# A change to a kernel

A Trainium2 kernel in Tile. Each change is traced through the code before it is run; then its result is given, and at the end why.

## The inputs

From the reference program:

~~~python
D_MODEL = 2048
BATCH = 1
SEQ = 256
DEPTH = 2
HEAD_DIM = 128
MIX_WIDTH = D_MODEL
ATTN_HEADS = (MIX_WIDTH // 2) // HEAD_DIM
ATTN_WIDTH = ATTN_HEADS * HEAD_DIM
GMLP_WIDTH = MIX_WIDTH - ATTN_WIDTH
GMLP_GROUPS = 8
GMLP_GROUP_DIM = GMLP_WIDTH // GMLP_GROUPS
CHUNK = 128
DILATED_BRANCHES = ((128, 1), (512, 4), (2048, 16))
ROPE_THETA = 10000.0
D_FF = 4 * D_MODEL
NORM_EPS = 1e-6
LN_EPS = 1e-5
IN_WIDTH = 3 * ATTN_WIDTH + 2 * GMLP_WIDTH
kernel_name = "hybrid_dilated_attn_gmlp_trunk"
_drawn_inputs = setup_inputs
def setup_inputs(seed: int = 0) -> dict:
    key = jax.random.key(seed)
    ks = jax.random.split(key, 13)
    f32 = jnp.float32
    nrm = lambda k, shape, s: jax.random.normal(k, shape, f32) * s
    return {
        "x": nrm(ks[0], (BATCH, SEQ, D_MODEL), 1.0),
        "norm1_g": 1.0 + nrm(ks[1], (DEPTH, D_MODEL), 0.02),
        "w_in": nrm(ks[2], (DEPTH, D_MODEL, IN_WIDTH), D_MODEL ** -0.5),
        "gmlp_ln_g": 1.0 + nrm(ks[3], (DEPTH, GMLP_GROUPS, GMLP_GROUP_DIM), 0.02),
        "gmlp_ln_b": nrm(ks[4], (DEPTH, GMLP_GROUPS, GMLP_GROUP_DIM), 0.02),
        "w_spatial": nrm(ks[5], (DEPTH, GMLP_GROUPS, CHUNK, CHUNK), CHUNK ** -0.5),
        "b_spatial": 1.0 + nrm(ks[6], (DEPTH, GMLP_GROUPS, CHUNK), 0.1),
        "w_out": nrm(ks[7], (DEPTH, MIX_WIDTH, D_MODEL), MIX_WIDTH ** -0.5),
        "norm2_g": 1.0 + nrm(ks[8], (DEPTH, D_MODEL), 0.02),
        "w_up": nrm(ks[9], (DEPTH, D_MODEL, D_FF), D_MODEL ** -0.5),
        "w_down": nrm(ks[10], (DEPTH, D_FF, D_MODEL), D_FF ** -0.5),
        "final_g": 1.0 + nrm(ks[11], (D_MODEL,), 0.02),
    }
def setup_inputs(seed=0):
    import zlib
    import numpy as np
    out = dict(_drawn_inputs(seed))
    spreads = {}
    factors = {'norm1_g': 3.218, 'gmlp_ln_g': 7.991, 'gmlp_ln_b': 8.0, 'final_g': 8.41, 'norm2_g': 8.0}
    for name, (base, spread) in spreads.items():
        noise = np.random.default_rng([zlib.crc32(name.encode()), seed]).standard_normal(out[name].shape)
        drawn = base * np.exp(spread * noise) if base else spread * noise
        out[name] = __import__('jax').numpy.asarray(drawn.astype(out[name].dtype))
    for name, factor in factors.items():
        out[name] = (out[name] * factor).astype(out[name].dtype)
    return out
~~~

## The kernel

This version passes the check below.

~~~python
import math
from contextlib import ExitStack
import concourse.bass as bass
import concourse.tile as tile
from concourse import mybir
from concourse._compat import with_exitstack
F32 = mybir.dt.float32
F32R = mybir.dt.float32r
I32 = mybir.dt.int32
AF = mybir.ActivationFunctionType
OP = mybir.AluOpType
AX = mybir.AxisListType
P = 128
D = 2048
S = 256
DEPTH = 2
KC = D // P
NH = 8
AW = NH * P
INW = 5 * AW
DFF = 4 * D
NORM_EPS = 1e-6
LN_EPS = 1e-5
SCALE = P ** -0.5
GC0 = math.sqrt(2.0 / math.pi)
GC1 = GC0 * 0.044715
MAGIC = float(0x5F3759DF)
BRANCHES = ((128, 1), (512, 4), (2048, 16))
NEG = -1.0e30
RAW_BUFS = 3
SUB_BUFS = 5
AHEAD_DMA = 2
AHEAD_SUB = 3
BUDGET = 1.2
def constants():
    import numpy as np
    half = P // 2
    inv = (10000.0 ** (-np.arange(half, dtype=np.float64) / half)).astype(np.float32)
    ang = (np.arange(S, dtype=np.float32)[:, None] * inv[None, :]).astype(np.float64)
    cos, sin = np.cos(ang).T, np.sin(ang).T
    cos = np.concatenate([cos, cos], 0)
    sin = np.concatenate([-sin, sin], 0)
    d = P + np.arange(P)[:, None] - np.arange(2 * P)[None, :]
    n = np.zeros(d.shape)
    for window, dilation in BRANCHES:
        n += (d >= 0) & (d <= window) & (d % dilation == 0)
    mask = np.where(n > 0, np.log(np.maximum(n, 1)), NEG)
    tri = np.triu(np.ones((P, P)))
    return np.concatenate([cos, sin, mask, tri, np.eye(P)], 1).astype(np.float32)
@with_exitstack
def trunk(ctx: ExitStack, tc: tile.TileContext, xT, consts, gains, w_in, b_sp, w_sp, w_out, w_up, w_down, out):
    nc = tc.nc
    ctx.enter_context(tc.manual_schedule())
    cp = ctx.enter_context(tc.tile_pool(name="cp", bufs=1))
    wp = ctx.enter_context(tc.tile_pool(name="wp", bufs=1))
    tp = ctx.enter_context(tc.tile_pool(name="tp", bufs=1))
    pacc = ctx.enter_context(tc.tile_pool(name="pacc", bufs=4, space=bass.MemoryType.PSUM))
    paux = ctx.enter_context(tc.tile_pool(name="paux", bufs=4, space=bass.MemoryType.PSUM))
    vec, act, pe = nc.vector, nc.scalar, nc.tensor
    def t32(name, shape, bufs=1, tag=None):
        return tp.tile([P, *shape], F32, name=name, tag=tag or name, bufs=bufs)
    def acc_bank():
        return pacc.tile([P, 512], F32, name="acc", tag="acc")
    def aux_bank():
        return paux.tile([P, 512], F32, name="aux", tag="aux")
    class WTile:
        def __init__(self, src, kc, n):
            self.src, self.kc, self.n = src, kc, n
            self.raw = None
            self.hi, self.lo = [None, None], [None, None]
        def load(self):
            self.raw = wp.tile([P, self.kc, self.n], F32, name="raw", tag="raw", bufs=RAW_BUFS)
            h = self.kc // 2
            for i in range(2):
                nc.sync.dma_start(
                    self.raw[:, i * h:(i + 1) * h, :],
                    self.src[i * h * P:(i + 1) * h * P, :].rearrange("(k p) n -> p k n", p=P),
                ) if self.first else None
            if not self.first:
                nc.sync.dma_start(self.raw, self.src.rearrange("(k p) n -> p k n", p=P))
        first = False
        def split(self, i):
            h = self.kc // 2
            r = self.raw[:, i * h:(i + 1) * h, :]
            hi = wp.tile([P, h, self.n], F32R, name="hi", tag="hi", bufs=SUB_BUFS)
            lo = wp.tile([P, h, self.n], F32R, name="lo", tag="lo", bufs=SUB_BUFS)
            act.activation(hi, r, AF.Copy)
            vec.tensor_tensor(lo, r, hi.bitcast(F32), op=OP.subtract)
            self.hi[i], self.lo[i] = hi, lo
    con = cp.tile([P, 1024], F32, name="con")
    cols = cp.tile([P, (2 * DEPTH + 1) * KC + 2 * DEPTH * NH], F32, name="cols")
    g_all = cols[:, 0:(2 * DEPTH + 1) * KC].rearrange("p (a b) -> p a b", b=KC)
    lnb = cols[:, (2 * DEPTH + 1) * KC:].rearrange("p (a b c) -> p a b c", a=DEPTH, b=2)
    cos, sin = con[:, 0:256], con[:, 256:512]
    mask, tri, ident = con[:, 512:768], con[:, 768:896], con[:, 896:1024]
    ones = cp.tile([P, P], F32, name="ones")
    x = cp.tile([P, KC, S], F32, name="x")
    hs = cp.tile([P, KC, 2, S], F32R, name="hs")
    queue = []
    now = [0]
    def later(delay, cost, fn):
        queue.append((now[0] + delay, cost, fn))
    def run_queue(budget):
        while queue and queue[0][0] <= now[0] and budget > 0:
            _, cost, fn = queue.pop(0)
            budget -= cost
            fn()
    def flush():
        while queue:
            _, _, fn = queue.pop(0)
            fn()
    class Norm:
        def __init__(self, g):
            self.g = g
            self.acc = None
        def chunks(self, c, n=2, last=False):
            for j in range(c, c + n):
                if last:
                    vec.tensor_scalar(x[:, j, :], x[:, j, :], g_all[:, self.g, j:j + 1], None, op0=OP.mult)
                    continue
                act.activation(hs[:, j, 0, :], x[:, j, :], AF.Copy, scale=g_all[:, self.g, j:j + 1])
                vec.scalar_tensor_tensor(hs[:, j, 1, :], x[:, j, :], g_all[:, self.g, j:j + 1],
                                         hs[:, j, 0, :].bitcast(F32), op0=OP.mult, op1=OP.subtract)
        def square(self, c):
            if self.acc is None:
                self.acc = t32("nacc", [2, S])
                act.activation(self.acc, x[:, c:c + 2, :], AF.Square)
            else:
                sq = t32("nsq", [2, S])
                act.activation(sq, x[:, c:c + 2, :], AF.Square)
                vec.tensor_tensor(self.acc, self.acc, sq, op=OP.add)
        def factor(self):
            ps = aux_bank()
            for tt in range(2):
                for j in range(2):
                    pe.matmul(ps[:, tt:tt + 1], lhsT=self.acc[:, j, tt * P:(tt + 1) * P], rhs=ones[:, 0:1],
                              start=(tt == 0 and j == 0), stop=(j == 1), skip_group_check=True)
            self.r = t32("nr", [2])
            rsqrt(self.r, ps[:, 0:2], 1.0 / D, NORM_EPS, 2)
            self.diag = t32("ndiag", [2, P])
            for tt in range(2):
                vec.tensor_scalar(self.diag[:, tt, :], ident, self.r[:, tt:tt + 1], None, op0=OP.mult)
        def spread(self):
            self.ps = aux_bank()
            pe.matmul(self.ps[:, 0:S], lhsT=ones, rhs=self.diag.rearrange("p a b -> p (a b)"), start=True, stop=True)
            self.R = t32("nR", [S])
            act.activation(self.R, self.ps[:, 0:S], AF.Copy)
    def rsqrt(y, src, scale, eps, n):
        v = t32("rv", [n], tag=f"rv{n}")
        t = t32("rt", [n], tag=f"rt{n}")
        vec.tensor_scalar(v, src, scale, eps, op0=OP.mult, op1=OP.add)
        vec.tensor_scalar(t.bitcast(I32), v.bitcast(I32), 1, None, op0=OP.logical_shift_right)
        vec.tensor_scalar(y.bitcast(I32), t.bitcast(I32), -1.0, MAGIC, op0=OP.mult, op1=OP.add)
        for _ in range(3):
            vec.tensor_tensor(t, v, y, op=OP.mult)
            vec.tensor_tensor(t, t, y, op=OP.mult)
            vec.tensor_scalar(t, t, -0.5, 1.5, op0=OP.mult, op1=OP.add)
            vec.tensor_tensor(y, y, t, op=OP.mult)
    steps = []
    def transposed(w, rows0, nk, col0, ncols, moving, after):
        for c in range(0, ncols, 256):
            bank = [None]
            nt = nk // 8
            for kt in range(nt):
                wt = WTile(w[rows0 + kt * 8 * P:rows0 + (kt + 1) * 8 * P, col0 + c:col0 + c + 256], 8, 256)
                for i in range(2):
                    def mm(wt=wt, i=i, kt=kt, bank=bank):
                        if kt == 0 and i == 0:
                            bank[0] = acc_bank()
                        ps = bank[0]
                        for cb in range(2):
                            for k in range(4):
                                kk = kt * 8 + i * 4 + k
                                o = ps[:, cb * S:(cb + 1) * S]
                                hi = wt.hi[i][:, k, cb * P:(cb + 1) * P]
                                lo = wt.lo[i][:, k, cb * P:(cb + 1) * P]
                                xh, xl = moving(kk)
                                end = kk == nk - 1
                                pe.matmul(o, lhsT=hi, rhs=xh, start=(kk == 0 and cb == 0), stop=False,
                                          skip_group_check=True)
                                pe.matmul(o, lhsT=hi, rhs=xl, start=False, stop=False, skip_group_check=True)
                                pe.matmul(o, lhsT=lo, rhs=xh, start=False, stop=end, skip_group_check=True)
                    done = kt == nt - 1 and i == 1
                    steps.append((wt, i, mm, (lambda c=c, bank=bank: after(c, bank[0])) if done else None))
    def natural(w, col0, ncols, after):
        for c in range(0, ncols, 512):
            bank = [None, None]
            for kt in range(4):
                wt = WTile(w[kt * 4 * P:(kt + 1) * 4 * P, col0 + c:col0 + c + 512], 4, 512)
                for i in range(2):
                    def mm(wt=wt, i=i, kt=kt, bank=bank):
                        if kt == 0 and i == 0:
                            bank[:] = [acc_bank(), acc_bank()]
                        for k in range(2):
                            kk = kt * 4 + i * 2 + k
                            for tt in range(2):
                                xh = hs[:, kk, 0, tt * P:(tt + 1) * P]
                                xl = hs[:, kk, 1, tt * P:(tt + 1) * P]
                                hi, lo = wt.hi[i][:, k, :], wt.lo[i][:, k, :]
                                pe.matmul(bank[tt], lhsT=xh, rhs=hi, start=(kk == 0), stop=False)
                                pe.matmul(bank[tt], lhsT=xh, rhs=lo, start=False, stop=False)
                                pe.matmul(bank[tt], lhsT=xl, rhs=hi, start=False, stop=(kk == KC - 1))
                    done = kt == 3 and i == 1
                    steps.append((wt, i, mm, (lambda c=c, bank=bank: after(c, bank)) if done else None))
    def mark(fn):
        steps.append((None, 0, fn, None))
    def from_hs(k):
        return hs[:, k, 0, :], hs[:, k, 1, :]
    def from_tiles(tiles, n):
        return lambda k: (tiles[k // n][0][:, k % n, 0, :], tiles[k // n][0][:, k % n, 1, :])
    def new_half(cell):
        cell[0] = tp.tile([P, NH, 2, S], F32R, name="half", tag="half", bufs=2)
    def gelu(z, y, shape):
        u = t32("gu", shape, tag="tmpA", bufs=2)
        act.activation(u, z, AF.Square)
        vec.tensor_scalar(u, u, GC1, GC0, op0=OP.mult, op1=OP.add)
        vec.tensor_tensor(u, u, z, op=OP.mult)
        act.activation(u, u, AF.Tanh)
        vec.tensor_scalar(u, u, 0.5, 0.5, op0=OP.mult, op1=OP.add)
        vec.tensor_tensor(y, u, z, op=OP.mult)
    def update(norm, c, ps, final, last):
        vec.tensor_tensor(x[:, c:c + 2, :], x[:, c:c + 2, :], ps.rearrange("p (a b) -> p a b", a=2), op=OP.add)
        if final:
            if last:
                norm.square(c)
                norm.chunks(c, last=True)
            else:
                norm.chunks(c)
                norm.square(c)
    def layer(l, n1, n2, n3, last):
        par = {}
        def start():
            sb = t32("spb", [NH, P])
            nc.gpsimd.dma_start(sb, bass.AP(tensor=b_sp.tensor, offset=b_sp.offset + l * AW,
                                            ap=[[0, P], [P, NH], [1, P]]))
            ws = tp.tile([P, NH, P], F32, name="wsp", tag="wsp", bufs=1)
            nc.gpsimd.dma_start(ws, w_sp[l])
            par["spb"], par["wsp"] = sb, ws
            nc.gpsimd.tensor_tensor(ws, ws, tri[:, None, :].to_broadcast([P, NH, P]), op=OP.mult)
            par["vt"] = t32("vt", [2, AW])
            par["y"] = t32("gy", [2, AW])
        def shift():
            for i in range(2):
                ps = aux_bank()
                pe.matmul(ps, lhsT=ones, rhs=par["wsp"][:, 4 * i:4 * i + 4, :].rearrange("p a b -> p (a b)"),
                          start=True, stop=True)
                for g in range(4 * i, 4 * i + 4):
                    sb = par["spb"][:, g, :]
                    vec.scalar_tensor_tensor(sb, ps[:, (g - 4 * i) * P:(g - 4 * i + 1) * P], lnb[:, l, 1, g:g + 1], sb,
                                             op0=OP.mult, op1=OP.add)
        mark(start)
        mix_a, mix_g = [None], [None]
        qk = {}
        def after_v(c, bank):
            for tt in range(2):
                act.activation(par["vt"][:, tt, c:c + 512], bank[tt], AF.Copy, scale=n1.r[:, tt:tt + 1])
        def rope():
            n1.factor()
        def rope2():
            n1.spread()
            n1.cos, n1.sin = t32("cosR", [S]), t32("sinR", [S])
            vec.tensor_tensor(n1.cos, cos, n1.ps[:, 0:S], op=OP.mult)
            vec.tensor_tensor(n1.sin, sin, n1.ps[:, 0:S], op=OP.mult)
        def after_qk(name, j, ps):
            v3 = ps.rearrange("p (a b) -> p a b", a=2)
            sw = t32("sw", [2, S], bufs=1, tag="tmpB")
            h = P // 2
            act.activation(sw[0:h], v3[h:P], AF.Copy)
            act.activation(sw[h:P], v3[0:h], AF.Copy)
            o = t32(name, [2, S], bufs=2)
            vec.tensor_tensor(o, v3, n1.cos[:, None, :].to_broadcast([P, 2, S]), op=OP.mult)
            vec.tensor_tensor(sw, sw, n1.sin[:, None, :].to_broadcast([P, 2, S]), op=OP.mult)
            vec.tensor_tensor(o, o, sw, op=OP.add)
            qk[name] = o
            if name == "q":
                q, k = qk["q"], qk["k"]
                later(2, 3.0, lambda: scores(j, q, k))
        def scores(j, q, k):
            s1, s0 = aux_bank(), aux_bank()
            for h in range(2):
                pe.matmul(s1[:, h * S:(h + 1) * S], lhsT=q[:, h, P:S], rhs=k[:, h, :], start=(h == 0), stop=True,
                          skip_group_check=True)
            for h in range(2):
                pe.matmul(s0[:, h * P:(h + 1) * P], lhsT=q[:, h, 0:P], rhs=k[:, h, 0:P], start=(h == 0), stop=True,
                          skip_group_check=True)
            p1, p0 = t32("p1", [2, S], bufs=1), t32("p0", [2, P], bufs=1)
            m = t32("mx", [2, 2])
            den = t32("den", [2, 2])
            for n, (s, p, w) in enumerate(((s1, p1, S), (s0, p0, P))):
                vec.scalar_tensor_tensor(p, s[:, 0:2 * w].rearrange("p (a b) -> p a b", a=2), SCALE,
                                         mask[:, None, 2 * P - w:].to_broadcast([P, 2, w]), op0=OP.mult, op1=OP.add)
                vec.tensor_reduce(m[:, n, :], p, axis=AX.X, op=OP.max, negate=True)
                for h in range(2):
                    act.activation(p[:, h, :], p[:, h, :], AF.Exp, bias=m[:, n, h:h + 1],
                                   accum_out=den[:, n, h:h + 1])
            later(1, 1.5, lambda: normalise(j, p1, p0, den))
        def normalise(j, p1, p0, den):
            vec.reciprocal(den, den)
            for n, p in enumerate((p1, p0)):
                for h in range(2):
                    vec.tensor_scalar(p[:, h, :], p[:, h, :], den[:, n, h:h + 1], None, op0=OP.mult)
            later(1, 0.5, lambda: turn(j, p1, p0))
        def turn(j, p1, p0):
            pts = []
            for h in range(2):
                ps = aux_bank()
                for n, src in enumerate((p0[:, h, :], p1[:, h, 0:P], p1[:, h, P:S])):
                    pe.transpose(ps[:, n * P:(n + 1) * P], src, ident)
                pt = t32("pt", [3 * P], bufs=2)
                act.activation(pt, ps[:, 0:3 * P], AF.Copy)
                pts.append(pt)
            later(1, 1.0, lambda: values(j, pts))
        def values(j, pts):
            ps = aux_bank()
            vt = par["vt"]
            for h in range(2):
                c = (2 * j + h) * P
                pe.matmul(ps[:, h * S:(h + 1) * S], lhsT=vt[:, 0, c:c + P], rhs=pts[h][:, 0:S], start=(h == 0),
                          stop=False, skip_group_check=True)
                pe.matmul(ps[:, h * S + P:(h + 1) * S], lhsT=vt[:, 1, c:c + P], rhs=pts[h][:, S:3 * P], start=False,
                          stop=True, skip_group_check=True)
            if mix_a[0] is None:
                new_half(mix_a)
            to_half(mix_a[0], 2 * j, ps.rearrange("p (a b) -> p a b", a=2))
        def to_half(t, c, src):
            act.activation(t[:, c:c + 2, 0, :], src, AF.Copy)
            vec.tensor_tensor(t[:, c:c + 2, 1, :], src, t[:, c:c + 2, 0, :].bitcast(F32), op=OP.subtract)
        def after_gv(c, bank):
            for tt in range(2):
                z = t32("gz", [512], tag="tmpB", bufs=1)
                act.activation(z, bank[tt], AF.Copy, scale=n1.r[:, tt:tt + 1])
                gelu(z, par["y"][:, tt, c:c + 512], [512])
            later(1, 1.5, lambda c=c: stats(c))
        def stats(c):
            if "mv" not in par:
                par["mv"] = t32("mv", [2, 2 * NH])
            for tt in range(2):
                for g in range(c // P, c // P + 4):
                    st = t32("bst", [6], bufs=2)
                    vec.bn_stats(st, par["y"][:, tt, g * P:(g + 1) * P])
                    mv2 = t32("bmv", [2], bufs=2)
                    vec.bn_aggr(mv2, st)
                    n = tt * NH + g
                    vec.tensor_copy(par["mv"][:, :, n:n + 1], mv2[:, :, None])
            if c:
                later(1, 1.5, layer_norm)
        def layer_norm():
            rs = t32("lrs", [2 * NH])
            rsqrt(rs, par["mv"][:, 1, :], 1.0, LN_EPS, 2 * NH)
            par["rs"] = rs
            for tt in range(2):
                later(0, 1.5, lambda tt=tt: layer_norm2(tt, 0))
                later(0, 1.5, lambda tt=tt: layer_norm2(tt, 1))
            for j in range(4):
                later(1, 0.7, lambda j=j: spatial(j))
        def layer_norm2(tt, half):
            y, rs, mv = par["y"], par["rs"], par["mv"]
            for g in range(half * 4, half * 4 + 4):
                n = tt * NH + g
                yg = y[:, tt, g * P:(g + 1) * P]
                vec.tensor_scalar(yg, yg, mv[:, 0, n:n + 1], rs[:, n:n + 1], op0=OP.subtract, op1=OP.mult)
        def spatial(j):
            ps = aux_bank()
            for h in range(2):
                g = 2 * j + h
                for c in range(2):
                    pe.matmul(ps[:, (2 * h + c) * P:(2 * h + c + 1) * P], lhsT=par["y"][:, c, g * P:(g + 1) * P],
                              rhs=par["wsp"][:, g, :], start=(h == 0 and c == 0), stop=True, skip_group_check=True)
            if "sp" not in par:
                par["sp"] = t32("sp", [NH, S], tag="vt")
            for h in range(2):
                g = 2 * j + h
                vec.scalar_tensor_tensor(par["sp"][:, g, :].rearrange("p (a b) -> p a b", a=2),
                                         ps[:, h * S:(h + 1) * S].rearrange("p (a b) -> p a b", a=2),
                                         lnb[:, l, 0, g:g + 1],
                                         par["spb"][:, g, None, :].to_broadcast([P, 2, P]),
                                         op0=OP.mult, op1=OP.add)
        def after_gu(c, ps):
            z = t32("uz", [2, S], tag="tmpB", bufs=1)
            vec.tensor_tensor(z, ps.rearrange("p (a b) -> p a b", a=2), n1.R[:, None, :].to_broadcast([P, 2, S]),
                              op=OP.mult)
            u = t32("ug", [2, S], tag="ug", bufs=2)
            gelu(z, u, [2, S])
            later(0, 1.5, lambda: gate(c // P, u))
        def gate(g, u):
            vec.tensor_tensor(u, u, par["sp"][:, g:g + 2, :], op=OP.mult)
            if mix_g[0] is None:
                new_half(mix_g)
            to_half(mix_g[0], g, u)
        base = len(steps)
        natural(w_in[l], 2 * AW, AW, after_v)
        hook(base + 1, n1.factor)
        hook(base + 4, rope2)
        hook(base + 6, shift)
        for j in range(4):
            transposed(w_in[l], 0, KC, AW + j * 256, 256, from_hs, lambda c, ps, j=j: after_qk("k", j, ps))
            transposed(w_in[l], 0, KC, j * 256, 256, from_hs, lambda c, ps, j=j: after_qk("q", j, ps))
        natural(w_in[l], 4 * AW, AW, after_gv)
        transposed(w_in[l], 0, KC, 3 * AW, AW, from_hs, after_gu)
        mark(flush)
        both = from_tiles([mix_a, mix_g], NH)
        transposed(w_out[l], 0, KC, 0, D, both, lambda c, ps: update(n2, c // P, ps, True, False))
        hid = [[None] for _ in range(8)]
        def after_up(e):
            def f(c, ps):
                if hid[e][0] is None:
                    new_half(hid[e])
                z = t32("mz", [2, S], tag="tmpA", bufs=2)
                vec.tensor_tensor(z, ps.rearrange("p (a b) -> p a b", a=2), n2.R[:, None, :].to_broadcast([P, 2, S]),
                                  op=OP.mult)
                vec.scalar_tensor_tensor(z, z, 0.0, z, op0=OP.max, op1=OP.mult)
                to_half(hid[e][0], c // P, z)
            return f
        base = len(steps)
        for e in range(9):
            if e < 8:
                transposed(w_up[l], 0, KC, e * 1024, 1024, from_hs, after_up(e))
            if e:
                transposed(w_down[l], (e - 1) * 1024, 8, 0, D, from_tiles([hid[e - 1]], NH),
                           lambda c, ps, e=e: update(n3, c // P, ps, e == 8, last))
        hook(base + 1, n2.factor)
        hook(base + 2, n2.spread)
    hooks = {}
    def hook(i, fn):
        hooks.setdefault(i, []).append(fn)
    norms = [Norm(i) for i in range(2 * DEPTH + 1)]
    for l in range(DEPTH):
        layer(l, norms[2 * l], norms[2 * l + 1], norms[2 * l + 2], l == DEPTH - 1)
    subs = [(wt, i) for wt, i, _, _ in steps if wt is not None]
    tiles = [wt for wt, i in subs if i == 0]
    loaded, split = [0], [0]
    def load_to(n):
        while loaded[0] < min(n, len(tiles)):
            tiles[loaded[0]].load()
            loaded[0] += 1
    def split_to(n):
        while split[0] < min(n, len(subs)):
            wt, i = subs[split[0]]
            wt.split(i)
            split[0] += 1
    tiles[0].first = True
    xv = xT.rearrange("(k p) t -> p k t", p=P)
    nc.scalar.dma_start(cols, gains)
    nc.scalar.dma_start(x[:, 0:2, :], xv[:, 0:2, :])
    load_to(1)
    nc.scalar.dma_start(x[:, 2:4, :], xv[:, 2:4, :])
    for c in range(4, KC, 4):
        nc.scalar.dma_start(x[:, c:c + 4, :], xv[:, c:c + 4, :])
    nc.gpsimd.dma_start(con, consts)
    vec.memset(ones, 1.0)
    norms[0].chunks(0, 2)
    split_to(1)
    norms[0].chunks(2, 2)
    for c in range(4, KC, 2):
        norms[0].chunks(c, 2)
        if c == 6:
            load_to(2)
            split_to(2)
    for c in range(0, KC, 2):
        norms[0].square(c)
    done = 0
    for n, (wt, i, mm, after) in enumerate(steps):
        now[0] = done
        if wt is None:
            mm()
        else:
            load_to((done + 1) // 2 + 1 + AHEAD_DMA)
            split_to(done + 1 + AHEAD_SUB)
            mm()
            done += 1
            if after is not None:
                after()
        for fn in hooks.get(n, []):
            fn()
        run_queue(BUDGET)
    flush()
    n = norms[-1]
    n.factor()
    n.spread()
    ov = out.rearrange("(k p) t -> p k t", p=P)
    for c in range(0, KC, 2):
        vec.tensor_tensor(x[:, c:c + 2, :], x[:, c:c + 2, :], n.R[:, None, :].to_broadcast([P, 2, S]), op=OP.mult)
        if c % 4 == 2:
            nc.sync.dma_start(ov[:, c - 2:c + 2, :], x[:, c - 2:c + 2, :])
def kernel(x, norm1_g, w_in, gmlp_ln_g, gmlp_ln_b, w_spatial, b_spatial, w_out, norm2_g, w_up, w_down, final_g):
    import numpy as np
    import concourse.bacc as bacc
    from concourse.bass_utils import run_bass_kernel_spmd
    a = {k: np.asarray(v) for k, v in locals().items() if k not in ("np", "bacc", "run_bass_kernel_spmd")}
    gains = np.stack([v for l in range(DEPTH) for v in (a["norm1_g"][l], a["norm2_g"][l])] + [a["final_g"]])
    norm = np.stack([a["gmlp_ln_g"], a["gmlp_ln_b"]], 1)
    arrays = {
        "xT": a["x"][0].T,
        "consts": constants(),
        "gains": np.concatenate([gains.reshape(-1, P).T, norm.reshape(-1, P).T], 1),
        "w_in": a["w_in"],
        "b_sp": a["b_spatial"],
        "w_sp": a["w_spatial"].transpose(0, 3, 1, 2),
        "w_out": a["w_out"],
        "w_up": a["w_up"],
        "w_down": a["w_down"],
    }
    arrays = {f"in_{k}": np.ascontiguousarray(v) for k, v in arrays.items()}
    nc = bacc.Bacc("TRN2", target_bir_lowering=False, num_devices=1)
    args = [nc.dram_tensor(k, v.shape, mybir.dt.from_np(v.dtype), kind="ExternalInput").ap() for k, v in arrays.items()]
    args.append(nc.dram_tensor("out", (D, S), F32, kind="ExternalOutput").ap())
    with tile.TileContext(nc) as tc:
        trunk(tc, *args)
    r = run_bass_kernel_spmd(nc, [arrays], core_ids=[0])
    return np.ascontiguousarray(r.results[0]["out"].T)[None]
~~~

## The check

Each version is built for the chip and then run in the instruction-level simulator with its race detector on. The run must end, and the outputs must be finite and agree with the reference within bounds. A version can fail by a data race, a semaphore race, a deadlock, NaN or inf, wrong values, a read of memory that it has not written, or a refusal by the build. The simulator fills memory that was never written with NaN and refuses most reads of bytes that still belong to an earlier tile. Tile gives a tile its slot at its first write; tiles of one tag take their slots in the order in which the code first writes them, while other ready work may be reordered; a deadlock over slots is found when the kernel is built.

## Change 1, to the kernel above

~~~diff
--- before.py
+++ after.py
@@ -54,13 +54,13 @@
     cp = ctx.enter_context(tc.tile_pool(name="cp", bufs=1))
     wp = ctx.enter_context(tc.tile_pool(name="wp", bufs=1))
     tp = ctx.enter_context(tc.tile_pool(name="tp", bufs=1))
-    pacc = ctx.enter_context(tc.tile_pool(name="pacc", bufs=4, space=bass.MemoryType.PSUM))
+    pacc = ctx.enter_context(tc.tile_pool(name="pacc", bufs=2, space=bass.MemoryType.PSUM))
     paux = ctx.enter_context(tc.tile_pool(name="paux", bufs=4, space=bass.MemoryType.PSUM))
     vec, act, pe = nc.vector, nc.scalar, nc.tensor
     def t32(name, shape, bufs=1, tag=None):
         return tp.tile([P, *shape], F32, name=name, tag=tag or name, bufs=bufs)
-    def acc_bank():
-        return pacc.tile([P, 512], F32, name="acc", tag="acc")
+    def acc_banks():
+        return pacc.tile([P, 2, 512], F32, name="acc", tag="acc")
     def aux_bank():
         return paux.tile([P, 512], F32, name="aux", tag="aux")
     class WTile:
@@ -96,53 +96,62 @@
     ones = cp.tile([P, P], F32, name="ones")
     x = cp.tile([P, KC, S], F32, name="x")
     hs = cp.tile([P, KC, 2, S], F32R, name="hs")
-    queue = []
+    queue, due = [], []
     now = [0]
     def later(delay, cost, fn):
         queue.append((now[0] + delay, cost, fn))
+    def soon(delay, fn):
+        due.append((now[0] + delay, fn))
     def run_queue(budget):
+        for item in [i for i in due if i[0] <= now[0]]:
+            due.remove(item)
+            item[1]()
         while queue and queue[0][0] <= now[0] and budget > 0:
             _, cost, fn = queue.pop(0)
             budget -= cost
             fn()
+    def run_until(done):
+        while not done():
+            queue.pop(0)[2]()
     def flush():
-        while queue:
-            _, _, fn = queue.pop(0)
-            fn()
+        while due:
+            due.pop(0)[1]()
+        run_until(lambda: not queue)
     class Norm:
         def __init__(self, g):
             self.g = g
-            self.acc = None
-        def chunks(self, c, n=2, last=False):
+            self.acc = []
+        def chunks(self, c, n=2):
             for j in range(c, c + n):
-                if last:
-                    vec.tensor_scalar(x[:, j, :], x[:, j, :], g_all[:, self.g, j:j + 1], None, op0=OP.mult)
-                    continue
                 act.activation(hs[:, j, 0, :], x[:, j, :], AF.Copy, scale=g_all[:, self.g, j:j + 1])
                 vec.scalar_tensor_tensor(hs[:, j, 1, :], x[:, j, :], g_all[:, self.g, j:j + 1],
                                          hs[:, j, 0, :].bitcast(F32), op0=OP.mult, op1=OP.subtract)
-        def square(self, c):
-            if self.acc is None:
-                self.acc = t32("nacc", [2, S])
-                act.activation(self.acc, x[:, c:c + 2, :], AF.Square)
+        def square(self, c, alone=False):
+            sq = t32("nsq", [2, S], tag="cross", bufs=2) if self.acc else t32("nacc", [2, S])
+            act.activation(sq, x[:, c:c + 2, :], AF.Square)
+            if not self.acc or alone:
+                self.acc.append(sq)
             else:
-                sq = t32("nsq", [2, S])
-                act.activation(sq, x[:, c:c + 2, :], AF.Square)
-                vec.tensor_tensor(self.acc, self.acc, sq, op=OP.add)
+                vec.tensor_tensor(self.acc[0], self.acc[0], sq, op=OP.add)
         def factor(self):
             ps = aux_bank()
             for tt in range(2):
-                for j in range(2):
-                    pe.matmul(ps[:, tt:tt + 1], lhsT=self.acc[:, j, tt * P:(tt + 1) * P], rhs=ones[:, 0:1],
-                              start=(tt == 0 and j == 0), stop=(j == 1), skip_group_check=True)
+                n = 0
+                for a in self.acc:
+                    for j in range(2):
+                        n += 1
+                        pe.matmul(ps[:, tt:tt + 1], lhsT=a[:, j, tt * P:(tt + 1) * P], rhs=ones[:, 0:1],
+                                  start=(tt == 0 and n == 1), stop=(n == 2 * len(self.acc)), skip_group_check=True)
             self.r = t32("nr", [2])
             rsqrt(self.r, ps[:, 0:2], 1.0 / D, NORM_EPS, 2)
             self.diag = t32("ndiag", [2, P])
             for tt in range(2):
                 vec.tensor_scalar(self.diag[:, tt, :], ident, self.r[:, tt:tt + 1], None, op0=OP.mult)
-        def spread(self):
+        def spread(self, copy=True):
             self.ps = aux_bank()
             pe.matmul(self.ps[:, 0:S], lhsT=ones, rhs=self.diag.rearrange("p a b -> p (a b)"), start=True, stop=True)
+            if not copy:
+                return
             self.R = t32("nR", [S])
             act.activation(self.R, self.ps[:, 0:S], AF.Copy)
     def rsqrt(y, src, scale, eps, n):
@@ -152,81 +161,85 @@
         vec.tensor_scalar(t.bitcast(I32), v.bitcast(I32), 1, None, op0=OP.logical_shift_right)
         vec.tensor_scalar(y.bitcast(I32), t.bitcast(I32), -1.0, MAGIC, op0=OP.mult, op1=OP.add)
         for _ in range(3):
-            vec.tensor_tensor(t, v, y, op=OP.mult)
-            vec.tensor_tensor(t, t, y, op=OP.mult)
-            vec.tensor_scalar(t, t, -0.5, 1.5, op0=OP.mult, op1=OP.add)
-            vec.tensor_tensor(y, y, t, op=OP.mult)
+            vec.scalar_tensor_tensor(t, y, -0.5, y, op0=OP.mult, op1=OP.mult)
+            vec.tensor_tensor(t, t, v, op=OP.mult)
+            vec.scalar_tensor_tensor(y, t, 1.5, y, op0=OP.add, op1=OP.mult)
     steps = []
-    def transposed(w, rows0, nk, col0, ncols, moving, after):
-        for c in range(0, ncols, 256):
-            bank = [None]
-            nt = nk // 8
-            for kt in range(nt):
-                wt = WTile(w[rows0 + kt * 8 * P:rows0 + (kt + 1) * 8 * P, col0 + c:col0 + c + 256], 8, 256)
-                for i in range(2):
-                    def mm(wt=wt, i=i, kt=kt, bank=bank):
-                        if kt == 0 and i == 0:
-                            bank[0] = acc_bank()
-                        ps = bank[0]
-                        for cb in range(2):
-                            for k in range(4):
-                                kk = kt * 8 + i * 4 + k
-                                o = ps[:, cb * S:(cb + 1) * S]
-                                hi = wt.hi[i][:, k, cb * P:(cb + 1) * P]
-                                lo = wt.lo[i][:, k, cb * P:(cb + 1) * P]
-                                xh, xl = moving(kk)
-                                end = kk == nk - 1
-                                pe.matmul(o, lhsT=hi, rhs=xh, start=(kk == 0 and cb == 0), stop=False,
-                                          skip_group_check=True)
-                                pe.matmul(o, lhsT=hi, rhs=xl, start=False, stop=False, skip_group_check=True)
-                                pe.matmul(o, lhsT=lo, rhs=xh, start=False, stop=end, skip_group_check=True)
-                    done = kt == nt - 1 and i == 1
-                    steps.append((wt, i, mm, (lambda c=c, bank=bank: after(c, bank[0])) if done else None))
+    def transposed(w, rows0, nk, col0, ncols, moving, after, pairs=0):
+        nt = nk // 8
+        order = [(c, kt) for c in range(0, ncols, 256) for kt in range(nt)]
+        for n in range(pairs):
+            order[4 * n + 1], order[4 * n + 2] = order[4 * n + 2], order[4 * n + 1]
+        accs = {}
+        for c, kt in order:
+            wt = WTile(w[rows0 + kt * 8 * P:rows0 + (kt + 1) * 8 * P, col0 + c:col0 + c + 256], 8, 256)
+            for i in range(2):
+                def mm(wt=wt, i=i, kt=kt, c=c):
+                    if kt == 0 and i == 0:
+                        accs[c] = acc_banks()
+                    for cb in range(2):
+                        ps = accs[c][:, cb, :]
+                        for k in range(4):
+                            kk = kt * 8 + i * 4 + k
+                            xs = moving(kk)
+                            pe.matmul(ps, lhsT=wt.hi[i][:, k, cb * P:(cb + 1) * P], rhs=xs.rearrange("p a b -> p (a b)"),
+                                      start=(kk == 0), stop=False, skip_group_check=True)
+                            pe.matmul(ps[:, S:], lhsT=wt.lo[i][:, k, cb * P:(cb + 1) * P], rhs=xs[:, 0, :],
+                                      start=False, stop=(kk == nk - 1), skip_group_check=True)
+                done = kt == nt - 1 and i == 1
+                steps.append((wt, i, mm, (lambda c=c: after(c, accs[c])) if done else None))
     def natural(w, col0, ncols, after):
         for c in range(0, ncols, 512):
-            bank = [None, None]
+            acc = [None]
             for kt in range(4):
                 wt = WTile(w[kt * 4 * P:(kt + 1) * 4 * P, col0 + c:col0 + c + 512], 4, 512)
                 for i in range(2):
-                    def mm(wt=wt, i=i, kt=kt, bank=bank):
+                    def mm(wt=wt, i=i, kt=kt, acc=acc):
                         if kt == 0 and i == 0:
-                            bank[:] = [acc_bank(), acc_bank()]
+                            acc[0] = acc_banks()
                         for k in range(2):
                             kk = kt * 4 + i * 2 + k
                             for tt in range(2):
                                 xh = hs[:, kk, 0, tt * P:(tt + 1) * P]
                                 xl = hs[:, kk, 1, tt * P:(tt + 1) * P]
                                 hi, lo = wt.hi[i][:, k, :], wt.lo[i][:, k, :]
-                                pe.matmul(bank[tt], lhsT=xh, rhs=hi, start=(kk == 0), stop=False)
-                                pe.matmul(bank[tt], lhsT=xh, rhs=lo, start=False, stop=False)
-                                pe.matmul(bank[tt], lhsT=xl, rhs=hi, start=False, stop=(kk == KC - 1))
+                                ps = acc[0][:, tt, :]
+                                pe.matmul(ps, lhsT=xh, rhs=hi, start=(kk == 0), stop=False)
+                                pe.matmul(ps, lhsT=xh, rhs=lo, start=False, stop=False)
+                                pe.matmul(ps, lhsT=xl, rhs=hi, start=False, stop=(kk == KC - 1))
                     done = kt == 3 and i == 1
-                    steps.append((wt, i, mm, (lambda c=c, bank=bank: after(c, bank)) if done else None))
+                    steps.append((wt, i, mm, (lambda c=c, acc=acc: after(c, acc[0])) if done else None))
     def mark(fn):
         steps.append((None, 0, fn, None))
     def from_hs(k):
-        return hs[:, k, 0, :], hs[:, k, 1, :]
+        return hs[:, k, :, :]
     def from_tiles(tiles, n):
-        return lambda k: (tiles[k // n][0][:, k % n, 0, :], tiles[k // n][0][:, k % n, 1, :])
+        return lambda k: tiles[k // n][0][:, k % n, :, :]
     def new_half(cell):
         cell[0] = tp.tile([P, NH, 2, S], F32R, name="half", tag="half", bufs=2)
-    def gelu(z, y, shape):
-        u = t32("gu", shape, tag="tmpA", bufs=2)
+    def gelu(z, u, then):
         act.activation(u, z, AF.Square)
-        vec.tensor_scalar(u, u, GC1, GC0, op0=OP.mult, op1=OP.add)
-        vec.tensor_tensor(u, u, z, op=OP.mult)
-        act.activation(u, u, AF.Tanh)
-        vec.tensor_scalar(u, u, 0.5, 0.5, op0=OP.mult, op1=OP.add)
-        vec.tensor_tensor(y, u, z, op=OP.mult)
+        def inner():
+            vec.scalar_tensor_tensor(u, u, GC0 / (4 * GC1), z, op0=OP.add, op1=OP.mult)
+            act.activation(u, u, AF.Tanh, scale=8 * GC1)
+            soon(1, outer)
+        def outer():
+            then(u, z)
+        soon(1, inner)
+    def joined(z, ps, scale=1.0):
+        cross = t32("cross", [2, S], bufs=2)
+        act.activation(cross, ps[:, :, S:], AF.Copy, scale=scale)
+        if scale == 1.0:
+            vec.tensor_tensor(z, cross, ps[:, :, 0:S], op=OP.add)
+        else:
+            vec.scalar_tensor_tensor(z, ps[:, :, 0:S], scale, cross, op0=OP.mult, op1=OP.add)
     def update(norm, c, ps, final, last):
-        vec.tensor_tensor(x[:, c:c + 2, :], x[:, c:c + 2, :], ps.rearrange("p (a b) -> p a b", a=2), op=OP.add)
+        vec.tensor_tensor(x[:, c:c + 2, :], x[:, c:c + 2, :], ps[:, :, 0:S], op=OP.add)
+        vec.tensor_tensor(x[:, c:c + 2, :], x[:, c:c + 2, :], ps[:, :, S:], op=OP.add)
         if final:
-            if last:
-                norm.square(c)
-                norm.chunks(c, last=True)
-            else:
+            if not last:
                 norm.chunks(c)
-                norm.square(c)
+            norm.square(c, last and c == KC - 2)
     def layer(l, n1, n2, n3, last):
         par = {}
         def start():
@@ -251,24 +264,24 @@
         mark(start)
         mix_a, mix_g = [None], [None]
         qk = {}
-        def after_v(c, bank):
+        def after_v(c, ps):
             for tt in range(2):
-                act.activation(par["vt"][:, tt, c:c + 512], bank[tt], AF.Copy, scale=n1.r[:, tt:tt + 1])
+                act.activation(par["vt"][:, tt, c:c + 512], ps[:, tt, :], AF.Copy, scale=n1.r[:, tt:tt + 1])
         def rope():
-            n1.factor()
-        def rope2():
             n1.spread()
             n1.cos, n1.sin = t32("cosR", [S]), t32("sinR", [S])
             vec.tensor_tensor(n1.cos, cos, n1.ps[:, 0:S], op=OP.mult)
             vec.tensor_tensor(n1.sin, sin, n1.ps[:, 0:S], op=OP.mult)
+            n1.half = t32("nhalf", [2])
+            vec.tensor_scalar(n1.half, n1.r, 0.5, None, op0=OP.mult)
         def after_qk(name, j, ps):
-            v3 = ps.rearrange("p (a b) -> p a b", a=2)
-            sw = t32("sw", [2, S], bufs=1, tag="tmpB")
+            o = t32(name, [2, S], bufs=2)
+            joined(o, ps)
+            sw = t32("sw", [2, S], bufs=1, tag="tmpA")
             h = P // 2
-            act.activation(sw[0:h], v3[h:P], AF.Copy)
-            act.activation(sw[h:P], v3[0:h], AF.Copy)
-            o = t32(name, [2, S], bufs=2)
-            vec.tensor_tensor(o, v3, n1.cos[:, None, :].to_broadcast([P, 2, S]), op=OP.mult)
+            act.activation(sw[0:h], o[h:P], AF.Copy)
+            act.activation(sw[h:P], o[0:h], AF.Copy)
+            vec.tensor_tensor(o, o, n1.cos[:, None, :].to_broadcast([P, 2, S]), op=OP.mult)
             vec.tensor_tensor(sw, sw, n1.sin[:, None, :].to_broadcast([P, 2, S]), op=OP.mult)
             vec.tensor_tensor(o, o, sw, op=OP.add)
             qk[name] = o
@@ -325,12 +338,14 @@
         def to_half(t, c, src):
             act.activation(t[:, c:c + 2, 0, :], src, AF.Copy)
             vec.tensor_tensor(t[:, c:c + 2, 1, :], src, t[:, c:c + 2, 0, :].bitcast(F32), op=OP.subtract)
-        def after_gv(c, bank):
+        def after_gv(c, ps):
+            z, u = t32("gz", [2, 512], tag="tmpB"), t32("gu", [2, 512], tag="tmpA")
             for tt in range(2):
-                z = t32("gz", [512], tag="tmpB", bufs=1)
-                act.activation(z, bank[tt], AF.Copy, scale=n1.r[:, tt:tt + 1])
-                gelu(z, par["y"][:, tt, c:c + 512], [512])
-            later(1, 1.5, lambda c=c: stats(c))
+                act.activation(z[:, tt, :], ps[:, tt, :], AF.Copy, scale=n1.half[:, tt:tt + 1])
+            def then(u, z):
+                vec.scalar_tensor_tensor(par["y"][:, :, c:c + 512], u, 1.0, z, op0=OP.add, op1=OP.mult)
+                later(1, 1.5, lambda: stats(c))
+            gelu(z, u, then)
         def stats(c):
             if "mv" not in par:
                 par["mv"] = t32("mv", [2, 2 * NH])
@@ -366,8 +381,9 @@
                 for c in range(2):
                     pe.matmul(ps[:, (2 * h + c) * P:(2 * h + c + 1) * P], lhsT=par["y"][:, c, g * P:(g + 1) * P],
                               rhs=par["wsp"][:, g, :], start=(h == 0 and c == 0), stop=True, skip_group_check=True)
-            if "sp" not in par:
+            if j == 0:
                 par["sp"] = t32("sp", [NH, S], tag="vt")
+            par["gates"] = 2 * j + 2
             for h in range(2):
                 g = 2 * j + h
                 vec.scalar_tensor_tensor(par["sp"][:, g, :].rearrange("p (a b) -> p a b", a=2),
@@ -376,38 +392,43 @@
                                          par["spb"][:, g, None, :].to_broadcast([P, 2, P]),
                                          op0=OP.mult, op1=OP.add)
         def after_gu(c, ps):
-            z = t32("uz", [2, S], tag="tmpB", bufs=1)
-            vec.tensor_tensor(z, ps.rearrange("p (a b) -> p a b", a=2), n1.R[:, None, :].to_broadcast([P, 2, S]),
-                              op=OP.mult)
-            u = t32("ug", [2, S], tag="ug", bufs=2)
-            gelu(z, u, [2, S])
-            later(0, 1.5, lambda: gate(c // P, u))
+            z, u = t32("uz", [2, S], tag="tmpB"), t32("ug", [2, S], tag="tmpA")
+            joined(z, ps, 0.5)
+            vec.tensor_tensor(z, z, n1.R[:, None, :].to_broadcast([P, 2, S]), op=OP.mult)
+            def then(u, z):
+                vec.scalar_tensor_tensor(u, u, 1.0, z, op0=OP.add, op1=OP.mult)
+                soon(1, lambda: gate(c // P, u))
+            gelu(z, u, then)
         def gate(g, u):
+            run_until(lambda: par.get("gates", 0) > g)
             vec.tensor_tensor(u, u, par["sp"][:, g:g + 2, :], op=OP.mult)
             if mix_g[0] is None:
                 new_half(mix_g)
             to_half(mix_g[0], g, u)
         base = len(steps)
         natural(w_in[l], 2 * AW, AW, after_v)
-        hook(base + 1, n1.factor)
-        hook(base + 4, rope2)
-        hook(base + 6, shift)
+        if l == 0:
+            for i in range(KC // 4):
+                hook(base + 2 + i, lambda i=i: (n1.square(4 * i), n1.square(4 * i + 2)))
+        hook(base + 6, n1.factor)
+        hook(base + 8, rope)
+        hook(base + 10, shift)
         for j in range(4):
             transposed(w_in[l], 0, KC, AW + j * 256, 256, from_hs, lambda c, ps, j=j: after_qk("k", j, ps))
             transposed(w_in[l], 0, KC, j * 256, 256, from_hs, lambda c, ps, j=j: after_qk("q", j, ps))
         natural(w_in[l], 4 * AW, AW, after_gv)
         transposed(w_in[l], 0, KC, 3 * AW, AW, from_hs, after_gu)
+        both = from_tiles([mix_a, mix_g], NH)
         mark(flush)
-        both = from_tiles([mix_a, mix_g], NH)
-        transposed(w_out[l], 0, KC, 0, D, both, lambda c, ps: update(n2, c // P, ps, True, False))
+        transposed(w_out[l], 0, KC, 0, D, both, lambda c, ps: update(n2, c // P, ps, True, False), pairs=1)
         hid = [[None] for _ in range(8)]
         def after_up(e):
             def f(c, ps):
                 if hid[e][0] is None:
                     new_half(hid[e])
-                z = t32("mz", [2, S], tag="tmpA", bufs=2)
-                vec.tensor_tensor(z, ps.rearrange("p (a b) -> p a b", a=2), n2.R[:, None, :].to_broadcast([P, 2, S]),
-                                  op=OP.mult)
+                z = t32("mz", [2, S], tag="tmpA")
+                joined(z, ps)
+                vec.tensor_tensor(z, z, n2.R[:, None, :].to_broadcast([P, 2, S]), op=OP.mult)
                 vec.scalar_tensor_tensor(z, z, 0.0, z, op0=OP.max, op1=OP.mult)
                 to_half(hid[e][0], c // P, z)
             return f
@@ -440,24 +461,22 @@
             split[0] += 1
     tiles[0].first = True
     xv = xT.rearrange("(k p) t -> p k t", p=P)
+    def load_x(c, n):
+        nc.sync.dma_start(x[:, c:c + n, :], xv[:, c:c + n, :])
     nc.scalar.dma_start(cols, gains)
-    nc.scalar.dma_start(x[:, 0:2, :], xv[:, 0:2, :])
+    load_x(0, 2)
     load_to(1)
-    nc.scalar.dma_start(x[:, 2:4, :], xv[:, 2:4, :])
-    for c in range(4, KC, 4):
-        nc.scalar.dma_start(x[:, c:c + 4, :], xv[:, c:c + 4, :])
+    load_x(2, 2)
+    load_x(4, 4)
+    load_to(2)
+    load_x(8, 4)
+    load_to(3)
+    load_x(12, 4)
     nc.gpsimd.dma_start(con, consts)
     vec.memset(ones, 1.0)
-    norms[0].chunks(0, 2)
-    split_to(1)
-    norms[0].chunks(2, 2)
-    for c in range(4, KC, 2):
+    for c in range(0, KC, 2):
         norms[0].chunks(c, 2)
-        if c == 6:
-            load_to(2)
-            split_to(2)
-    for c in range(0, KC, 2):
-        norms[0].square(c)
+        split_to(c // 2 + 1 if c < 10 else 0)
     done = 0
     for n, (wt, i, mm, after) in enumerate(steps):
         now[0] = done
@@ -476,12 +495,12 @@
     flush()
     n = norms[-1]
     n.factor()
-    n.spread()
+    n.spread(copy=False)
     ov = out.rearrange("(k p) t -> p k t", p=P)
-    for c in range(0, KC, 2):
-        vec.tensor_tensor(x[:, c:c + 2, :], x[:, c:c + 2, :], n.R[:, None, :].to_broadcast([P, 2, S]), op=OP.mult)
-        if c % 4 == 2:
-            nc.sync.dma_start(ov[:, c - 2:c + 2, :], x[:, c - 2:c + 2, :])
+    for c in range(KC):
+        vec.scalar_tensor_tensor(x[:, c, :], x[:, c, :], g_all[:, n.g, c:c + 1], n.ps[:, 0:S], op0=OP.mult, op1=OP.mult)
+        if c % 2:
+            nc.sync.dma_start(ov[:, c - 1:c + 1, :], x[:, c - 1:c + 1, :])
 def kernel(x, norm1_g, w_in, gmlp_ln_g, gmlp_ln_b, w_spatial, b_spatial, w_out, norm2_g, w_up, w_down, final_g):
     import numpy as np
     import concourse.bacc as bacc
~~~

### Trace

1. Hunks in order.
- `pacc` goes to `bufs=2` with `[P, 2, 512]` tiles.
- A `due` list, `soon` and `run_until` are added.
- `Norm.acc` becomes a list, and `nsq` moves to tag `cross` (2 bufs).
- `spread(copy=)` is added, and `rsqrt` uses three ops per iteration.
- `transposed` issues one 512-column matmul for `hi` and one 256-column matmul for `lo`, with `pairs`.
- `natural` uses one two-bank tile.
- `gelu` is deferred; `joined` is new; `update` does two adds.
- Hooks move to base+2..5, +6, +8 and +10. `n1.half` is new.
- `after_qk`, `after_gv`, `after_gu` and `after_up` use `tmpA`/`tmpB` with one buffer.
- `gate` forces the queue. `w_out` gets `pairs=1`.
- The x loads move to `nc.sync`, and the final scaling is fused.

2. PSUM space. An acc tile is 2*512*4 = 4096 B, which is 2 banks. Two of them take 4 banks and `paux` takes 4, so 8 of 8. Each matmul output, `accs[c][:, cb, :]` or `acc[0][:, tt, :]`, is 2 KiB and stays in one bank.

3. Accumulation in `transposed`. At kk=0 the `hi` matmul has start set and covers all 512 columns of bank cb. `lo` then adds to `ps[:, S:]` with start False, on columns whose bits are set. By kk=15 columns 0:256 hold hi·xh and 256:512 hold hi·xl + lo·xh. Each cb has its own bank, so the second start clears nothing of the first. The moving operand `hs[:, k, :, :]` is contiguous, 2*256 = 512 columns, at the limit and legal. Columns 0:256 never get a stop. The Trainium skill's PSUM page says `last_mm` has no observable effect, the calls carry `skip_group_check=True`, and only written bits decide the data. The sum is complete.

4. `joined`. ScalarE copies columns S: of both banks to `cross`. VectorE then reads `cross` and `ps[:, :, 0:S]`, so the two reads of the bank are ordered by `cross`. Only one tensor input is in PSUM. With scale 0.5 both parts are halved. `update` adds both parts to x in two ops, each with one PSUM input.

5. `rsqrt`: t = -0.5·y·y, t *= v, y = (t+1.5)·y. This is Newton's step, as before.

6. GELU algebra. z = v/2 and u = v²/4. `inner` gives (v²/4 + GC0/(4·GC1))·v/2; times 8·GC1 that is v(GC1·v² + GC0). Then (tanh+1)·v/2 is right. In `after_gv` z uses `n1.half` = r/2. In `after_gu` z takes 0.5 and R.

7. Could a one-buffer `tmpA`/`tmpB` tile be re-requested while deferred code still needs the old one? `after_gu` at now=d sets `inner` d+1, `outer` d+2, `gate` d+3. The next `after_gu` is at d+4, since 2 tiles times 2 halves are 4 steps. All readers are issued before the next first write. `after_gv` calls are 8 steps apart and end at +2; the first `after_gu` follows at +4. The last q's `sw` is finished inside `after_qk`. `mark(flush)` empties `due`, chained `soon` items included, before `w_out`, so `mz` meets nothing old. No slot cycle arises.

8. Could `gate` pop an empty queue? Take D as the last `after_gv`. `outer` at D+2 queues `stats(512)`, which runs at D+3. `layer_norm` runs at D+4 and queues four `layer_norm2` and four `spatial`. At cost 1.5 against 1.2, one runs per step, at D+5 and D+6. `gate(0)` at D+7 pops two `layer_norm2` and `spatial(0)`, which sets gates=2 > 0. `gate(2)` needs gates=4, and `spatial(1)` is queued or done. `gate(6)`, last, in flush, needs 8, from `spatial(3)`. The queue is FIFO, so `values(3)` has read `vt` long before `sp` takes that slot. `due.remove` works on a snapshot whose items nothing else removes.

9. Hooks in layer 0. Squares run at base+2..5, reading x(0..15), unchanged until `w_out`. `factor` at base+6 writes `n1.r`; `after_v` first runs at base+7. `rope` at base+8 writes cos, sin, half and R. First `after_qk` is base+19. In the second block `n2.R` is written at base+2, and `after_up` reads it at base+3.

10. Norm lists. With one entry the matmuls are as before. In the last norm, `c == KC - 2` is 14 (c=1792, /128), so the square sits alone in a `cross` slot. `factor` issues 4 matmuls per tt, start only at the first. Column 1 finds its bit clear, overwrites, then adds. No `cross` tile follows, and two buffers exist.

11. `pairs=1`. The order is (0,0),(256,0),(0,1),(256,1). Both acc slots are open at once. The last `gu` acc was read in its own `after`, and the one before earlier, so both slots free. c=0 is updated at step 5, c=256 at step 7. c=512 asks at step 8 for the slot freed at 5. k 0..7 uses `mix_a`, 8..15 `mix_g`; both exist after flush.

12. `half` (2 bufs): `mix_a`, `mix_g`, then hid0 after `w_out`, hid1, and hid2 after down0. Each first write follows the last reader two tiles back.

13. Startup. `load_to(3)` fills the 3 raw slots. Splits reach 5 at c=8, needing tile 2 half 0, loaded, and 5 `hi`/`lo` slots, exactly `SUB_BUFS`. Step done=1 loads tile 3 after splits 0 and 1 read tile 0. Step done=2 splits sub 5 after sub 0's matmuls. All in issue order.

14. Space, bytes. cp: 4096+448+512+16384+32768 = 54208. wp: 24576+40960 = 65536. tp: nacc 2048, ndiag and nR 2048, half 32768, spb and wsp 8192, vt and gy 16384, cos/sin 2048, q/k 8192, p1/p0 3072, pt 3072, tmpA and tmpB 8192, cross 4096 = 90112, plus about 640 small. The total is 210496 against about 208 KiB. `ug`, `nsq` and the smaller tmps gave 12288 before, the same as now; only `nhalf` grows.

15. `after_qk`: `sw[0:64]` reads `o[64:128]` and the reverse on ScalarE, starts 0 and 64. `o` is overwritten only afterwards, a WAR that Tile orders. Values match the earlier swap.

16. Ending. x·g·`n.ps` has one PSUM tensor plus a pointer scalar. `chunks` no longer scales the last x, so g is applied once. Odd c stores rows c-1..c, all 16 chunks.

17. Weighing. No fault was found. The riskiest new access is the single-buffer `tmpA`/`tmpB` across deferred `gelu`, closed by `soon(1, outer)` and `soon(1, lambda: gate(...))` ending at d+3 before d+4. The forecast is a pass.

Verdict before the run: it passes the check (chance of passing: 88 in 100).

### Result

The version passed the check.

## Why change 1 passed

A near version deadlocked:

~~~text
DeadlockException: Deadlock detected!
Tile spb_8939 (needed by I-8940, InstDMACopy from kernel.py::238) is waiting for a slot of tag 'spb' (without tag= or offset=, a tile's tag is its name) of pool 'tp' (bufs=1); all of that tag's slots are held by spb_144.
Tile uz_2012 (needed by I-2016, InstTensorScalarPtr from kernel.py::226) is waiting for a slot of tag 'tmpB' of pool 'tp' (bufs=1); all of that tag's slots are held by uz_1893.
Tile raw_2106 (needed by I-2107, InstDMACopy from kernel.py::80) is waiting for a slot of tag 'raw' (without tag= or offset=, a tile's tag is its name) of pool 'wp' (bufs=3); all of that tag's slots are held by raw_1929, raw_1990, raw_2058.
[cut]
~~~

From that version to this one:

~~~diff
--- before.py
+++ after.py
@@ -97,16 +97,25 @@
     x = cp.tile([P, KC, S], F32, name="x")
     hs = cp.tile([P, KC, 2, S], F32R, name="hs")
-    queue = []
+    queue, due = [], []
     now = [0]
     def later(delay, cost, fn):
         queue.append((now[0] + delay, cost, fn))
+    def soon(delay, fn):
+        due.append((now[0] + delay, fn))
     def run_queue(budget):
+        for item in [i for i in due if i[0] <= now[0]]:
+            due.remove(item)
+            item[1]()
         while queue and queue[0][0] <= now[0] and budget > 0:
             _, cost, fn = queue.pop(0)
             budget -= cost
             fn()
+    def run_until(done):
+        while not done():
+            queue.pop(0)[2]()
     def flush():
-        while queue:
-            queue.pop(0)[2]()
+        while due:
+            due.pop(0)[1]()
+        run_until(lambda: not queue)
     class Norm:
         def __init__(self, g):
@@ -214,8 +223,8 @@
             vec.scalar_tensor_tensor(u, u, GC0 / (4 * GC1), z, op0=OP.add, op1=OP.mult)
             act.activation(u, u, AF.Tanh, scale=8 * GC1)
-            later(0, 1.0, outer)
+            soon(1, outer)
         def outer():
             then(u, z)
-        later(0, 1.0, inner)
+        soon(1, inner)
     def joined(z, ps, scale=1.0):
         cross = t32("cross", [2, S], bufs=2)
@@ -373,6 +382,7 @@
                     pe.matmul(ps[:, (2 * h + c) * P:(2 * h + c + 1) * P], lhsT=par["y"][:, c, g * P:(g + 1) * P],
                               rhs=par["wsp"][:, g, :], start=(h == 0 and c == 0), stop=True, skip_group_check=True)
-            if "sp" not in par:
+            if j == 0:
                 par["sp"] = t32("sp", [NH, S], tag="vt")
+            par["gates"] = 2 * j + 2
             for h in range(2):
                 g = 2 * j + h
@@ -388,7 +398,8 @@
             def then(u, z):
                 vec.scalar_tensor_tensor(u, u, 1.0, z, op0=OP.add, op1=OP.mult)
-                later(0, 1.5, lambda: gate(c // P, u))
+                soon(1, lambda: gate(c // P, u))
             gelu(z, u, then)
         def gate(g, u):
+            run_until(lambda: par.get("gates", 0) > g)
             vec.tensor_tensor(u, u, par["sp"][:, g:g + 2, :], op=OP.mult)
             if mix_g[0] is None:
~~~

The fragile place is the single slot of `tmpB` and of `tmpA`, which each `gelu` keeps across deferred calls. In the near version `inner` and `outer` went through `later(0, 1.0, ...)` into the budgeted FIFO.

Take D as the last `after_gv`. If the queue holds nothing else, `layer_norm` runs at D+2 and its four `layer_norm2` calls at D+3 to D+6. Two `spatial` calls run at D+7. The first `after_gu`, at D+4, puts `inner` behind all of these. The second, at D+8, writes its `uz` in `joined` before that `inner` is issued. Under `tc.manual_schedule()` the reader of the old tile then sits behind a write that waits for its slot. The message shows this: `uz_2012` needs `tmpB`, held by `uz_1893`. The `raw` wait and the `spb` wait are likely consequences.

Here `soon(1, inner)`, `soon(1, outer)` and `soon(1, lambda: gate(c // P, u))` are served first in `run_queue`, without budget. They run at d+1, d+2 and d+3, and the next `after_gu` comes at d+4. Since `gate` may now overtake `spatial`, `run_until(lambda: par.get("gates", 0) > g)` issues the missing ones first. The deciding rule, that under `tc.manual_schedule()` a slot is not freed by a reader issued behind the waiting write on the same engine, rests on the code and the message.

The trace in hindsight. The forecast was right. Step 7 decided it: last reader at d+3, next first write at d+4. Step 8 closed the companion risk, with `gate(0)` at D+7 popping two `layer_norm2` calls and `spatial(0)`. Recounted: 54208 + 65536 + 90112 + 640 = 210496 bytes, the small tiles padded to 32 bytes each. The step 11 indices hold counted from 0: c=0 is updated at 5, c=256 at 7, and c=512 starts at 8. The pass settles, for the build, the slot order and the space, and, for the simulator, the missing stop on columns 0:256 in step 3. Behaviour on a chip is not run.

To carry over. When readers of a single-buffer tile are deferred through a budgeted FIFO, count the step at which the last reader is issued, backlog included, against the step of the tag's next first write. If those calls are moved ahead of the queue, check that whatever they read is forced out first.
